# A change to a kernel

A Trainium2 kernel in raw Bass. Each change is traced through the code before it is run; then its result is given, and at the end why.

## The inputs

From the reference program:

~~~python
D_MODEL = 1024
BATCH = 1
SEQ = 1024
DEPTH = 2
GRID_W = 64
N_HEADS = 16
HEAD_DIM = D_MODEL // N_HEADS
NA_ROWS = 8
NA_COLS = 16
NA_QCOLS = NA_COLS
NA_KCOLS = 2 * NA_COLS
GQA_KV_HEADS = 4
GQA_GROUP = N_HEADS // GQA_KV_HEADS
Q_BLOCK = 128
ROPE_THETA = 10000.0
ROPE_PAIRS = HEAD_DIM // 4
N_GROUPS = 4
EXPERTS_PER_GROUP = 8
N_EXPERTS = N_GROUPS * EXPERTS_PER_GROUP
TOP_K = 2
D_EXPERT = D_MODEL // 2
MOE_BLOCK = 128
N_MIXERS = 2
N_NA_LAYERS = (DEPTH + 1) // 2
N_GQA_LAYERS = DEPTH // 2
DEEPNORM_ALPHA = (2 * DEPTH) ** 0.25
DEEPNORM_BETA = (8 * DEPTH) ** -0.25
ADA_INIT = 0.2
LN_EPS = 1e-5
RMS_EPS = 1e-6
DEPTH_2 = 1
CHUNK = 64
MLA_WIDTH = D_MODEL // 2
MLA_V_DIM = 64
MLA_HEADS = MLA_WIDTH // MLA_V_DIM
MLA_QK_NOPE = 64
MLA_QK_ROPE = 32
MLA_Q_RANK = D_MODEL // 4
MLA_KV_RANK = D_MODEL // 8
GDN_WIDTH = D_MODEL // 4
GDN_HEAD_DIM = 64
GDN_HEADS = GDN_WIDTH // GDN_HEAD_DIM
GDN_CONV = 4
POOL_WIDTH = D_MODEL - MLA_WIDTH - GDN_WIDTH
POOL_GROUPS = 4
def setup_inputs(seed=0):
    out = dict(first_inputs(seed))
    for name, value in second_inputs(seed + 1).items():
        if name != "x":
            out[name + "_2"] = value
    return out
def setup_inputs(seed=0):
    import zlib
    import numpy as np
    out = dict(_drawn_inputs(seed))
    spreads = {}
    factors = {'ada_b': 3.514,
     'na_rpb': 5.571,
     'gqa_q_norm': 8.0,
     'gqa_k_norm': 8.0,
     'moe_b_group': 5.332,
     'moe_b_expert': 4.68,
     'mla_q_norm_2': 8.0,
     'mla_kv_norm_2': 7.638,
     'gdn_a_log_2': 3.067,
     'gdn_out_norm_2': 19.689,
     'pool_scale_2': 10.57,
     'router_b_group_2': 28.07,
     'router_b_expert_2': 6.434}
    for name, (base, spread) in spreads.items():
        noise = np.random.default_rng([zlib.crc32(name.encode()), seed]).standard_normal(out[name].shape)
        drawn = base * np.exp(spread * noise) if base else spread * noise
        out[name] = __import__('jax').numpy.asarray(drawn.astype(out[name].dtype))
    for name, factor in factors.items():
        out[name] = (out[name] * factor).astype(out[name].dtype)
    return out
~~~

## The kernel

This version passes the check below. Parts that the changes do not touch are left out, as marked.

~~~python
import math
from contextlib import ExitStack
import numpy as np
import concourse.bass as bass
from concourse import mybir
P = 128
F32 = mybir.dt.float32
I32 = mybir.dt.int32
U32 = mybir.dt.uint32
ALU = mybir.AluOpType
ACT = mybir.ActivationFunctionType
AX = mybir.AxisListType
ds = bass.ds
S = 1024
D = 1024
TILES = S // P
GRID_W = 64
HEAD = 64
# ... lines 19 to 40 left out
    def sem(self, name):
        self.sems.append(self.nc.alloc_semaphore(f"{self.name}_{name}"))
        return self.sems[-1]
    def credit(self, pool, sems, source):
        spare = self.sb("spare", [1, 16])
        for sem in sems:
# ... lines 47 to 75 left out
def pair_attention(nc, name, qT, kT, v, oT, ident, ahead, *, heads, kv_heads):
    PAIRS, SHARE = heads // 2, heads // kv_heads
    UNITS, HALF = PAIRS * TILES, S // 2
    natural = oT.rearrange("p j (r g c) -> p j g r c", g=TILES, c=GRID_W // TILES)
    with Stage(nc, name) as st:
# ... lines 81 to 100 left out
        with st.block() as block:
# ... lines 102 to 107 left out
            def _(pe):
                def score(n):
                    j, t = n // TILES, n % TILES
                    for c in range(2):
                        for h in range(2):
                            half = slice(h * HEAD, (h + 1) * HEAD)
                            if c == 0 and n:
                                pe.wait_ge(p_ready, 2 * (n - 1) + h + 1)
                            last = pe.matmul(scores[h][:, c * HALF:(c + 1) * HALF], qT[half, j, t * P:(t + 1) * P],
                                             kT[half, 2 * j // SHARE, c * HALF:(c + 1) * HALF], start=True, stop=True)
# ... lines 118 to 156 left out
            def _(dve):
                def row_max(n):
                    dve.wait_ge(s_half, n + 1)
                    dve.tensor_reduce(parts[:, n % 2, 0:1], scores[0][:, 0:HALF], AX.X, ALU.max).then_inc(part_max, 1)
                    dve.wait_ge(s_ready, 2 * n + 1)
                    dve.tensor_reduce(parts[:, n % 2, 1:2], scores[0][:, HALF:], AX.X, ALU.max).then_inc(part_max, 1)
# ... lines 163 to 212 left out
def front(nc, name, a, w, mods, table, spread_table, keep, qT, kT, v, w_room):
    KC, CW, QW, RING, BANKS, LEAD = D // P, 512, 2048, 4, 4, 2
    QUARTERS = len(mods) * (6 * D // QW)
    STEPS, ITEMS = KC * (QUARTERS - 1), 48
    H, R, C = a["na_rpb"].shape[1:]
# ... lines 218 to 220 left out
    with Stage(nc, name) as st:
# ... lines 222 to 245 left out
        def quarter_of(q):
            weights, bias, which, dst = mods[q // 3]
            cols = slice(q % 3 * QW, (q % 3 + 1) * QW)
# ... lines 249 to 253 left out
        with st.block() as block:
# ... lines 255 to 310 left out
            def _(pe):
# ... lines 312 to 327 left out
                def by_channels(k, items):
                    pe.wait_ge(w0_in[k], 16)
                    pe.wait_ge(h_ready, k + 1)
                    for n in items:
# ... lines 332 to 378 left out
            def evacuate_item(eng, n, copy, scaled):
# ... lines 380 to 388 left out
                (scaled if c < 2 else copy)(dst, acc[n % BANKS][:, :]).then_inc(mm_cp[n % 2], 1)
# ... lines 390 to 403 left out
            def _(dve):
# ... lines 405 to 423 left out
                for k in range(KC):
                    pair = slice(2 * k, 2 * k + 2)
# ... lines 426 to 449 left out
def neighbour_pairs(nc, name, a, spread_table, qT, kT, v, flat, ident, raw, w_out, ahead, bias_room):
    H, PAIRS = 16, 8
    UNITS = PAIRS * TILES
    HALO = 3 * P
    with Stage(nc, name) as st:
# ... lines 455 to 480 left out
        with st.block() as block:
# ... lines 482 to 515 left out
            def _(pe):
                def score(n):
# ... lines 518 to 521 left out
                    for h in range(2):
                        half = slice(h * HEAD, (h + 1) * HEAD)
# ... lines 524 to 606 left out
            def _(act):
                copy = lambda o, i: act.activation(o, i, ACT.Copy)
                def exponentials(n):
                    cols = slice(0, keys(n)[1] * P)
# ... lines 611 to 630 left out
def last_norm(nc, name, x, given, alpha, x_out, pairs, gates, ident, x_room):
    HALF, DEEP = D // 2, 4
    with Stage(nc, name) as st:
# ... lines 634 to 642 left out
        scaled, y_done, z_done, summed, mean_done, warmed = (
            st.sem(n) for n in ("scaled", "y_done", "z_done", "summed", "mean_done", "warmed"))
        squared, eps_added, inv_done, root_done, centred, o_done = (
            st.sem(n) for n in ("squared", "eps_added", "inv_done", "root_done", "centred", "o_done"))
        with st.block() as block:
# ... lines 648 to 664 left out
            def _(pe):
                pe.wait_ge(scaled, 1)
                for t in range(TILES):
# ... lines 668 to 670 left out
                    for n in range(2):
                        for k, src in enumerate((first, second)):
                            last = pe.matmul(y[t % DEEP][:, n * HALF:(n + 1) * HALF], each[:, k, t], src[:, t, n * HALF:(n + 1) * HALF],
# ... lines 674 to 699 left out
            def _(dve):
# ... lines 701 to 715 left out
                def normed(t):
# ... lines 717 to 723 left out
                dve.tensor_tensor(each[:, :, :, :].rearrange("p k t q -> p (k t) q"), ident[:, :].unsqueeze(1).to_broadcast([P, 2 * TILES, P]),
                                  gates[:, :, :].rearrange("p k t -> p (k t)").unsqueeze(2).to_broadcast([P, 2 * TILES, P]), ALU.mult).then_inc(scaled, 1)
                for t in range(TILES + 2):
# ... lines 727 to 732 left out
                    if t >= 2:
                        normed(t - 2)
def norm_qkv(nc, name, x, given, alpha, x_out, pairs, gates, w, q_gain, k_gain, a, qT, kT, v, scale):
    KC, HALF, TURN, HQ, HK = D // P, D // 2, 2, 16, 4
    NH = HQ + HK
    W, QKW = w.shape[1], NH * HEAD
    GROUPS = W // 512
    FILLS = 5
    out_rows = x_out.rearrange("(r g c) n -> g r c n", g=TILES, c=GRID_W // TILES)
    with Stage(nc, name) as st:
        ident = a["kept_ident"]
        wt = st.sb("wt", [P, KC, W])
# ... lines 745 to 763 left out
        heads = lambda u: u.rearrange("p (h w) -> p h w", w=HEAD)
# ... lines 765 to 772 left out
        with st.block() as block:
# ... lines 774 to 841 left out
            def _(act):
# ... lines 843 to 854 left out
                def spread_qk(t):
                    cols = slice(t * P, (t + 1) * P)
# ... lines 857 to 923 left out
            def _(dve):
                step, shaped, turning = steps(dve, nv, 0), steps(dve, sd, 0), steps(dve, rv, 0)
                def combine(t):
# ... lines 927 to 931 left out
                    step(dve.bn_stats(bn[:, j, 0], z[:, j, 0:HALF]))
                    step(dve.bn_stats(bn[:, j, 1], z[:, j, HALF:]))
# ... lines 934 to 956 left out
                def rope(t):
                    u = qk[:, t % 2]
                    dve.wait_ge(squared, t + 1)
                    turning(dve.tensor_reduce(ms[:, :], heads(sq[:, :]), AX.X, ALU.add))
# ... lines 961 to 967 left out
                    for m, (h0, h1) in enumerate(parts):
                        last = dve.tensor_tensor(heads(u)[:, h0:h1], heads(u)[:, h0:h1], cos[:, m, t].unsqueeze(1).to_broadcast([P, h1 - h0, HEAD]), ALU.mult)
# ... lines 970 to 974 left out
                    dve.tensor_tensor(heads(out[:, 0:D]), heads(u)[:, 0:HQ], rn[:, 0:HQ].unsqueeze(2).to_broadcast([P, HQ, HEAD]), ALU.mult).then_inc(rope_done, 1)
                    for f in range(2):
                        last = dve.tensor_tensor(out[:, D:].rearrange("p (h f w) -> p h f w", f=2, w=HEAD)[:, :, f], heads(u)[:, HQ:],
                                                 rn[:, HQ:].unsqueeze(2).to_broadcast([P, HK, HEAD]), ALU.mult)
                    last.then_inc(rope_done, 1)
                def rope_last(m):
# ... lines 981 to 984 left out
                    last_step(dve.tensor_reduce(ms[:, h0:h1], heads(sq[:, h0 * HEAD:h1 * HEAD]), AX.X, ALU.add))
# ... lines 986 to 990 left out
                    last_step(dve.tensor_tensor(heads(u), heads(u), cos[:, m, LAST].unsqueeze(1).to_broadcast([P, h1 - h0, HEAD]), ALU.mult))
                    last_step(dve.tensor_tensor(u, u, turned_u, ALU.add))
                    dve.wait_ge(last_roots, m + 1)
                    if m == 0:
                        dve.wait_ge(turned, fills["qk", LAST - 1, 2] + 1)
                        dve.tensor_tensor(heads(out[:, 0:D]), heads(u), rn[:, 0:HQ].unsqueeze(2).to_broadcast([P, HQ, HEAD]), ALU.mult).then_inc(rope_done, 1)
                    else:
                        for f in range(2):
                            last = dve.tensor_tensor(out[:, D:].rearrange("p (h f w) -> p h f w", f=2, w=HEAD)[:, :, f], heads(u),
# ... lines 1000 to 1011 left out
def norm_mix(nc, name, x, given, alpha, x_out, pairs, gates, room, w, q_gain, kv_gain, w_uq, w_ukv, a, padded, qT, kT, v, scale, z_room):
    KC, HALF, TURN, MH, DK = D // P, D // 2, 2, 8, 96
    RQ, RKV, RR = 256, 128, 32
    LAT = RQ + RKV + RR
    W = w.shape[1]
    COLS = ((0, LAT), (LAT, LAT + 512), (LAT + 512, LAT + 1024), (LAT + 1024, W))
    GROUPS, UPS = len(COLS), 5
    proj = padded[GDN_TAPS - 1:, :]
    with Stage(nc, name) as st:
        ident = a["kept_ident"]
        wt = st.sb("wt", [P, KC, W])
# ... lines 1023 to 1031 left out
        pr, lat, latn, latT = st.sb("pr", [P, W - LAT]), spare.take([P, LAT]), st.sb("latn", [P, RQ + RKV + DK]), st.sb("latT", [P, 3, P])
# ... lines 1033 to 1053 left out
        with st.block() as block:
# ... lines 1055 to 1083 left out
            def _(pool):
                pool.memset(zero[:, :], 0.0).then_inc(zeroed, 1)
                pool.memset(latn[:, :], 0.0).then_inc(blank, 1)
                def spread_rope(t):
                    cols = slice(t * P, (t + 1) * P)
# ... lines 1089 to 1172 left out
            def _(act):
# ... lines 1174 to 1200 left out
                def spread_latents(t):
                    f = fills["lat", t, 0]
                    cols = slice(t * P, (t + 1) * P)
# ... lines 1204 to 1220 left out
                def keep_raised(t):
                    cols = slice(t * P, (t + 1) * P)
# ... lines 1223 to 1266 left out
            def _(dve):
                step, shaped, latent, turning = steps(dve, nv, 0), steps(dve, sd, 0), steps(dve, lv, 0), steps(dve, qv, 0)
                def combine(t):
# ... lines 1270 to 1274 left out
                    step(dve.bn_stats(bn[:, j, 0], z[:, j, 0:HALF]))
                    step(dve.bn_stats(bn[:, j, 1], z[:, j, HALF:]))
# ... lines 1277 to 1325 left out
def latent_attention(nc, name, qT, kT, v_dram, ident, ahead, *, heads, dk, taps, shifted, probs_room, held, keys):
    PAIRS = heads // 2
    UNITS = PAIRS * TILES
    TURN = 3
# ... lines 1330 to 1334 left out
    with Stage(nc, name) as st:
        v = st.sb("v", [P, TILES, heads * HEAD])
# ... lines 1337 to 1353 left out
        pre, mag, rel, lnp, gg, eb, beta, gc, kdf = (held["gates"][n] for n in GDN_GATES)
# ... lines 1355 to 1367 left out
        with st.block() as block:
# ... lines 1369 to 1452 left out
            def _(dve):
# ... lines 1454 to 1474 left out
                def gate_rates():
# ... lines 1476 to 1480 left out
                    setup(dve.reciprocal(beta[:, :, :], eb[:, :, :]))
# ... lines 1482 to 1484 left out
                def gate_decays():
                    dve.wait_ge(gate_p, 2)
                    setup(dve.tensor_tensor(flat(kdf), lasts, flat(gc), ALU.subtract))
# ... lines 1488 to 1554 left out
def out_norm(nc, name, weight_of, wr, given, x, alpha, x_out, h_out, keep, srcT, early, room, place=lambda k: k, x_room=None, z_room=None, x_tiles=TILES, side_room=None):
    KC, HALF, TURN = D // P, D // 2, 3
    R = wr.shape[2]
    gate, g, b, shift, scale = given
    with Stage(nc, name) as st:
# ... lines 1560 to 1571 left out
        SIDE = [slice(0, R), slice(P // 2, P // 2 + R)]
# ... lines 1573 to 1585 left out
        with st.block() as block:
# ... lines 1587 to 1609 left out
            def _(pe):
# ... lines 1611 to 1632 left out
                for t in range(TILES):
# ... lines 1634 to 1636 left out
                    for c, k in by_half if t == LAST else sorted(by_half, key=lambda v: v[1]):
                        last = pe.matmul(acc[t % 2][:, c * HALF:(c + 1) * HALF], srcT[:, place(k), t * P:(t + 1) * P],
                                         weight_of(k)[:, c * HALF:(c + 1) * HALF], start=k == 0, stop=k == KC - 1)
# ... lines 1640 to 1686 left out
            def _(dve):
# ... lines 1688 to 1700 left out
                def counted(t, c):
                    step(dve.bn_stats(bn[:, t % 2, c], z[:, t % 2, c * HALF:(c + 1) * HALF]))
                for t in range(TILES):
                    j = t % 2
                    if t == LAST:
                        if t in x_in:
                            dve.wait_ge(x_in[t], 16)
                        for c in range(2):
                            cols = slice(c * HALF, (c + 1) * HALF)
# ... lines 1710 to 1717 left out
                    else:
                        dve.wait_ge(mm_done, t + 1)
                        gated(t, slice(0, D))
# ... lines 1721 to 1723 left out
                        added(t, slice(0, D))
# ... lines 1725 to 1785 left out
        free, uses, before = [-1] * slots, [0] * slots, [None] * slots
# ... lines 1787 to 1797 left out
def mixture(nc, name, keep, bt, constants, h, wg, wu, wd, pairs, layer, row_table, gate_row, ahead, layout):
    F = wg.shape[-1]
    KC, FC = D // P, F // P
# ... lines 1801 to 1810 left out
    pins = slice(PINS[0], PINS[1] + 1, PINS[1] - PINS[0])
# ... lines 1812 to 1814 left out
    DEEP = 4 if layout.joint else 3
    ident, cst, raw, tok_id = (keep[n] for n in ("ident", "cst", "raw", "tok_id"))
    with Stage(nc, name) as st:
# ... lines 1818 to 1875 left out
        half = [slice(0, 4), slice(4, 8)]
# ... lines 1877 to 1886 left out
        def pieces(n):
            parts = layout.blocks[n][1]
            size = min(P if width == P else width & -width for _, _, width in parts)
            return [(r, slice(row + s, row + s + size)) for r, row, width in parts for s in range(0, width, size)]
# ... lines 1891 to 1899 left out
        def cols(e):
            return slice(e * 512, (e + 1) * 512)
        at = {}
        with st.block() as block:
# ... lines 1904 to 2185 left out
            def _(pe):
# ... lines 2187 to 2199 left out
                def list_pins():
                    for i in range(PINNED):
                        pe.wait_ge(d, at[f"pin{i}"])
                    for t in range(T):
                        for i in range(PINNED):
                            part = slice(i * HALF_P, (i + 1) * HALF_P)
# ... lines 2206 to 2399 left out
GDN_H = 4
GDN_W = GDN_H * HEAD
GDN_TAPS = 4
GDN_GATES = ("pre", "mag", "rel", "lnp", "gg", "eb", "beta", "gc", "kdf")
GDN_HELD = {"early": [11776], "z": [TILES, GDN_W], "square": [6, P], "small": [8, 64], "ab": [TILES, 2 * GDN_H], "al": [GDN_H], "dtb": [GDN_H], "og": [64]}
def gdn_loads(held, padded, first, first_ab, first_z, conv_w, a_log, dt_bias, out_gain, a):
    W, H = GDN_W, GDN_H
    early = held["early"]
    loads = [(held["ab"][:, :, :], rows(padded[GDN_TAPS - 1:, first_ab:first_ab + 2 * H])), (held["al"][:, :], a_log.partition_broadcast(P)),
             (held["dtb"][:, :], dt_bias.partition_broadcast(P)), (held["square"][:, :, :], a["gdn_square"]), (held["small"][:, :, :], a["gdn_small"]),
             (held["og"][:, :], out_gain.partition_broadcast(P)), (held["z"][:, :, :], rows(padded[GDN_TAPS - 1:, first_z:first_z + W]))]
    for s in range(GDN_TAPS):
        loads.append((early[:, 6144 + s * 3 * W:6144 + (s + 1) * 3 * W], conv_w[s].partition_broadcast(P)))
        for t in range(2):
            at = (t * GDN_TAPS + s) * 3 * W
            loads.append((early[:, at:at + 3 * W], padded[t * P + s:(t + 1) * P + s, first:first + 3 * W]))
# ... lines 2416 to 2420 left out
def gdn_views(held, flat):
    W = GDN_W
    early = held["early"]
    xt = early[:, 0:2 * GDN_TAPS * 3 * W].rearrange("p (j s n) -> p j s n", j=2, s=GDN_TAPS)
    cw = early[:, 6144:6144 + GDN_TAPS * 3 * W].rearrange("p (s n) -> p s n", s=GDN_TAPS)
    acc = early[:, 9216:9216 + 6 * W].rearrange("p (j n) -> p j n", j=2)
    homes = [flat[:, t * 3 * W:(t + 1) * 3 * W] for t in range(5)] + [acc[:, 0], acc[:, 1], xt[:, 1, 0]]
    return xt, cw, homes
def gdn(nc, name, padded, first, a, mixT, room, flat_room, held, past_keys, keys, dec, pooled, w_pool, ahead, kq_room):
    H, W = GDN_H, GDN_W
    G, STEPS = len(POOL_WINDOWS), TILES // 2
    HALF = TILES // 2
    LEVELS = 6
    N = 2 * TILES
    C = 64
    with Stage(nc, name) as st:
# ... lines 2437 to 2439 left out
        sq = early[:, 10752:10752 + 4 * W].rearrange("p (j n) -> p j n", j=2)
# ... lines 2441 to 2445 left out
        qkv = mid[:, :].rearrange("p (t n) -> p t n", t=TILES)
        X, XT, tt = (mid[:, n * 2048:(n + 1) * 2048].rearrange("p (n w) -> p n w", w=C) for n in range(3))
        osq = mid[:, 0:2048].rearrange("p (t n) -> p t n", t=TILES)
        KQT = keys[:, 0:4096].rearrange("p (n w) -> p n w", w=2 * C)
        kT = keys[:, 4096:6144].rearrange("p (n w) -> p n w", w=P)
        e = [keys[:, n * 2048:(n + 1) * 2048].rearrange("p (n w) -> p n w", w=C) for n in range(2)]
        glI = keys[:, 4096:6144].rearrange("p (n h w) -> p n h w", n=N, h=2)
        kb = sb("kb", [P, TILES, W])
        res = kb
        qd = sb("qd", [P, TILES, W])
        VR, KQ = Room(flat_room).take([P, TILES * H, 2 * C]), kq_room.rearrange("p (n w) -> p n w", w=2 * C)
        dec, at = dec.rearrange("p (n w) -> p n w", w=C), past_keys[:, 6:8, :].rearrange("p h (n w) -> p (h n) w", w=C)
        diag = at
        CUM, LAST, SAME, MINUS, LAST0 = range(5)
        past = past_keys[:, :, :].rearrange("p h s -> p (h s)")
        pp = past[:, 2048:4096].rearrange("p (t n) -> p t n", t=TILES)
        band = past[:, 4096:5632].rearrange("p (d g s) -> p d g s", d=3, g=G)
        pw = past[:, 5632:5632 + G // 2 * C].rearrange("p (a n) -> p a n", n=C)
        psc = past[:, 5760:5760 + G // 2]
        pdT = past[:, 6144:7168].rearrange("p (j n) -> p j n", j=2)
        ident = a["kept_ident"]
        ident2, upper, masks = small[:, 0], small[:, 1], small[:, 2:]
        beta, gc, kdf = (held["gates"][n] for n in ("beta", "gc", "kdf"))
        eg, nbe = (sb(n, [P, TILES, H]) for n in ("eg", "nbe"))
        glx = early[:, 6144:6144 + 2 * TILES * H].rearrange("p (c n) -> p c n", c=2)
        spot = lambda n, size: room[:, :, :].rearrange("p t n -> p (t n)")[:, n * TILES * H:(n + size) * TILES * H].rearrange("p (t h) -> p t h", t=TILES)
        ms, inv, rn = (spot(2 * n, 2) for n in range(3))
        ms2, inv2, rn2 = (spot(n, 1) for n in range(6, 9))
        ps = st.ps("ps", [P, 8, 512])
        su_v, su_a, su_p, dec_ready, gl_ready, z_ready = (st.sem(n) for n in ("su_v", "su_a", "su_p", "dec_ready", "gl_ready", "z_ready"))
        silu_done, squared, summed = (st.sem(n) for n in ("silu_done", "squared", "summed"))
        inv_ready, rn_ready, normed, kb_ready, scaled = (st.sem(n) for n in ("inv_ready", "rn_ready", "normed", "kb_ready", "scaled"))
        turned, turns_copied, atqk_done, at_ready, qk_ready = (st.sem(n) for n in ("turned", "turns_copied", "atqk_done", "at_ready", "qk_ready"))
        pair = lambda n: [st.sem(f"{n}{f}") for f in range(2)]
        e_ready, t_done, tt_ready, x_done, xt_done, x_ready, xt_ready = (
            pair(n) for n in ("e_ready", "t_done", "tt_ready", "x_done", "xt_done", "x_ready", "xt_ready"))
        uw_done, uw_v, uw_a, mq_done, mt_ready, qt_ready = (pair(n) for n in ("uw_done", "uw_v", "uw_a", "mq_done", "mt_ready", "qt_ready"))
        s_done, s_ready = pair("s_done"), pair("s_ready")
        kq_slot, mq_slot, b_done, within_done, qs_slot, inner_ready, o_ready = (
            st.sem(n) for n in ("kq_slot", "mq_slot", "b_done", "within_done", "qs_slot", "inner_ready", "o_ready"))
        res_turned = [st.sem(f"res_turned{f}") for f in range(2)]
        pool_in, ahead_in, pd_done, pd_cp, pm_done, pm_scaled = (
            st.sem(n) for n in ("pool_in", "ahead_in", "pd_done", "pd_cp", "pm_done", "pm_scaled"))
        o_done, o_sq, o_sum, o_inv, o_rn, o_scaled, out_ready = (
            st.sem(n) for n in ("o_done", "o_sq", "o_sum", "o_inv", "o_rn", "o_scaled", "out_ready"))
        flat = lambda v: v.rearrange("p t h -> p (t h)")
        wide = lambda v, n=C: v.unsqueeze(2).to_broadcast([P, v.shape[1], n])
        each = lambda v, n: v.unsqueeze(1).to_broadcast([P, n, C])
        heads = lambda v: v.rearrange("p t (h w) -> p t h w", w=C)
        per_head = lambda v, f: v[:, HALF * f:HALF * (f + 1)].unsqueeze(3).to_broadcast([P, HALF, H, C])
        items = lambda f: slice(16 * f, 16 * f + 16)
        by_head = lambda v: v.rearrange("p (t h) w -> p t h w", h=H)
        half = lambda c: slice(c * C, (c + 1) * C)
        def banks(b, n, w):
            return ps[:, b:b + n].rearrange("p b s -> p (b s)").rearrange("p (n w) -> p n w", w=w)
        T_BANK, X_BANK = (0, 2), (4, 6)
        TURN_BANK = {"k": ((0, 3), (6, 7)), "q": ((2, 5), (0, 3)), "kb": ((1, 4), (2, 1))}
        KQ_BANK = (4, 0)
        out_tiles = (0, 1, 4, 5), (2, 3, 6, 7)
        mix_part = lambda f, g: mixT[:, 2 * f + 1].rearrange("p (b a n) -> p b a n", b=2, a=2)[:, :, g]
        turned_bank = lambda f, g: 4 + g + 2 * f
        with st.block() as block:
            @block.sync
            def _(sp):
# ... lines 2510 to 2524 left out
                    sp.dma_start(dst, src).then_inc(ahead_in, 16)
                sp.wait_ge(ahead_in, 16 * (len(after_uw) + len(after_mt) + len(after_mq)))
            @block.vector
            def _(dve):
                setup = steps(dve, su_v, 0)
                def negative_keys():
                    dve.wait_ge(su_a, 3)
                    setup(dve.scalar_tensor_tensor(nbe[:, :, :], eg[:, :, :], -1.0, beta[:, :, :], ALU.mult, ALU.mult))
                def last_decay(c):
                    dve.wait_ge(su_a, 3)
                    for hp in range(2):
                        part = glx[half(hp), c].rearrange("p (t g h) -> p t g h", t=TILES, g=2)[:, :, :, hp]
                        for g in range(2):
                            dve.tensor_tensor(glI[half(hp), c:N:2, g], small[half(hp), 0].unsqueeze(1).to_broadcast([C, TILES, C]),
                                              part[:, :, g].unsqueeze(2).to_broadcast([C, TILES, C]), ALU.mult).then_inc(gl_ready, 1)
                def sums(t):
                    if t:
                        dve.wait_ge(squared, t)
                    dve.tensor_reduce(ms[:, t], sq[:, t % 2].rearrange("p (h w) -> p h w", w=C), AX.X, ALU.add).then_inc(summed, 1)
                def normalise(f):
                    t = slice(HALF * f, HALF * f + HALF)
                    dve.wait_ge(summed, HALF * (f + 1))
                    dve.tensor_scalar(ms[:, t], ms[:, t], RMS_EPS, None, ALU.add).then_inc(inv_ready, 1)
                    dve.wait_ge(inv_ready, 2 * f + 1)
                    dve.reciprocal(inv[:, t], ms[:, t]).then_inc(inv_ready, 1)
                def norm_keys(f):
                    t = slice(HALF * f, HALF * f + HALF)
                    v = heads(qkv[:, t, 0:2 * W])
                    dve.wait_ge(rn_ready, 2 * f + 2)
# ... lines 2554 to 2571 stand in the diff
                        dve.wait_ge(dec_ready, 4)
                    dve.wait_ge(atqk_done, f + 1)
                    dve.tensor_tensor(at[:, it], banks(KQ_BANK[f], 4, P)[:, :, 0:C], dec[:, it], ALU.mult).then_inc(at_ready, 1)
                    dve.tensor_tensor(KQ[:, it, C:2 * C], banks(KQ_BANK[f], 4, P)[:, :, C:2 * C], dec[:, it], ALU.mult).then_inc(qk_ready, 1)
                def level_input(lv, f):
                    it = items(f)
                    dve.tensor_tensor(e[lv % 2][:, it], at[:, it], each(masks[:, lv], 16), ALU.mult).then_inc(e_ready[f], 1)
                for t in range(TILES):
                    sums(t)
                    if t % HALF == HALF - 1:
# ... lines 2582 to 2592 stand in the diff
                    level_input(0, f)
                for lv in range(LEVELS):
                    for f in range(2):
                        it = items(f)
                        if lv == 0:
                            dve.wait_ge(e_ready[f], 1)
                            dve.tensor_tensor(XT[:, it], each(ident2, 16), e[0][:, it], ALU.subtract).then_inc(xt_ready[f], 1)
                            dve.wait_ge(t_done[f], 1)
                            dve.tensor_tensor(X[:, it], each(ident2, 16), banks(T_BANK[f], 2, C), ALU.subtract).then_inc(x_ready[f], 1)
                        else:
                            if lv < LEVELS - 1:
                                dve.wait_ge(x_done[f], lv)
                                dve.tensor_tensor(X[:, it], X[:, it], banks(X_BANK[f], 2, C), ALU.subtract).then_inc(x_ready[f], 1)
                            dve.wait_ge(xt_done[f], lv)
                            dve.tensor_tensor(XT[:, it], XT[:, it], banks(T_BANK[f], 2, C), ALU.subtract).then_inc(xt_ready[f], 1)
                        if lv + 1 < LEVELS:
                            level_input(lv + 1, f)
                    if 1 <= lv <= 2:
                        last_decay(lv - 1)
                for f in range(2):
                    dve.wait_ge(uw_done[f], 1)
                    for b in range(2):
                        n = 4 * f + b
                        dve.tensor_copy(UW[:, 4 * n:4 * n + 4].rearrange("p n w -> p (n w)"), ps[:, n]).then_inc(uw_v[f], 1)
                dve.wait_ge(gl_ready, 8)
                for f in range(2):
                    dve.wait_ge(mq_done[f], 1)
                    for m in range(2):
                        if m:
                            dve.wait_ge(qt_ready[f], 1)
                        b = 4 * f + 2 * m
                        dve.tensor_tensor(MT[:, 4 * b:4 * b + 8], banks(b, 2, P)[:, :, 0:C],
                                          glI[:, 2 * b:2 * b + 4].rearrange("p n h w -> p (n h) w"), ALU.add).then_inc(mt_ready[f], 1)
                for n in range(N - 1):
                    dve.wait_ge(s_done[0], n + 1)
                    dve.tensor_copy(states[:, n + 1, 0], ps[:, n % 2, 0:C]).then_inc(s_ready[0], 1)
                for g in range(2):
                    o = ps[:, 4 + g:8:2].rearrange("p b (n w) -> p b n w", w=C)
# ... lines 2631 to 2657 left out
            def _(act):
                setup = steps(act, su_a, 0)
                def spread_decays():
                    setup(act.activation(eg[:, :, :], gc[:, :, :], ACT.Exp))
                    setup(act.activation(kdf[:, :, :], kdf[:, :, :], ACT.Exp))
# ... lines 2663 to 2666 left out
                        act.wait_ge(su_p, 2 + b)
                        act.activation(dec[:, 8 * b:8 * b + 8], banks(4 + b, 1, C), ACT.Exp).then_inc(dec_ready, 1)
                def roots(f):
                    t = slice(HALF * f, HALF * f + HALF)
                    act.wait_ge(inv_ready, 2 * f + 2)
                    act.activation(rn[:, t, 0:H], inv[:, t, 0:H], ACT.Sqrt, scale=1.0 / C).then_inc(rn_ready, 1)
                    act.activation(rn[:, t, H:2 * H], inv[:, t, H:2 * H], ACT.Sqrt).then_inc(rn_ready, 1)
                def copy_turns(f):
                    fills = [(kind, m) for kind in ("k", "q", "kb") for m in range(2)]
                    for i, (kind, m) in enumerate(fills):
                        k0, bank = 8 * f + 4 * m, TURN_BANK[kind][f][m]
                        act.wait_ge(turned, 6 * f + i + 1)
                        if kind == "k":
                            act.activation(kT[:, k0:k0 + 4].rearrange("p n w -> p (n w)"), ps[:, bank], ACT.Copy).then_inc(turns_copied, 1)
                        else:
                            part = slice(C, 2 * C) if kind == "q" else slice(0, C)
                            act.activation(KQT[:, 2 * k0:2 * k0 + 8, part], banks(bank, 1, C), ACT.Copy).then_inc(turns_copied, 1)
                def silu(t):
                    act.activation(qkv[:, t], homes[t], ACT.Silu).then_inc(silu_done, 1)
                    act.wait_ge(silu_done, t)
                    if t >= 2:
                        act.wait_ge(summed, t - 1)
                    act.activation(sq[:, t % 2], qkv[:, t, 0:2 * W], ACT.Square).then_inc(squared, 1)
                for t in range(1, TILES):
                    silu(t)
                roots(0)
                roots(1)
                spread_decays()
                decays()
                copy_turns(0)
                copy_turns(1)
                act.activation(z[:, :, :], z[:, :, :], ACT.Silu).then_inc(z_ready, 1)
                act.wait_ge(z_ready, 1)
                for lv in range(1, LEVELS):
                    for f in range(2):
                        act.wait_ge(t_done[f], lv + 1)
                        act.activation(tt[:, items(f)], banks(T_BANK[f], 2, C), ACT.Copy).then_inc(tt_ready[f], 1)
                for f in range(2):
                    act.wait_ge(uw_done[f], 1)
                    for b in range(2, 4):
                        n = 4 * f + b
                        act.activation(UW[:, 4 * n:4 * n + 4].rearrange("p n w -> p (n w)"), ps[:, n], ACT.Copy).then_inc(uw_a[f], 1)
                for f in range(2):
                    act.wait_ge(mq_done[f], 1)
                    for m in (1, 0):
                        if m == 0:
                            act.wait_ge(mt_ready[f], 1)
                        b = 4 * f + 2 * m
                        act.activation(QT[:, 4 * b:4 * b + 8], banks(b, 2, P)[:, :, C:2 * C], ACT.Copy).then_inc(qt_ready[f], 1)
                for n in range(N - 1):
                    act.wait_ge(s_done[1], n + 1)
                    act.activation(states[:, n + 1, 1], ps[:, 2 + n % 2, 0:C], ACT.Copy).then_inc(s_ready[1], 1)
                    if n % 4 == 3 or n == N - 2:
                        b = n // 4
                        act.wait_ge(within_done, 8 * (b + 1))
                        act.activation(res[:, 2 * b:2 * b + 2].rearrange("p t n -> p (t n)"), ps[:, 4 + b], ACT.Copy).then_inc(inner_ready, 1)
                def out_squares(g):
                    act.wait_ge(o_ready, 3 + 2 * g)
                    parts = lambda v: v.rearrange("p (b a t) n -> p b a (t n)", b=2, a=2)[:, :, g]
                    act.activation(parts(osq), parts(res), ACT.Square).then_inc(o_sq, 1)
                def out_roots(g):
                    group = lambda v: v.rearrange("p (b a t) h -> p b a (t h)", b=2, a=2)[:, :, g]
                    act.wait_ge(o_sum, 3 * g + 3)
                    act.activation(group(rn2), group(inv2), ACT.Sqrt).then_inc(o_rn, 1)
                def copy_means(u):
                    act.wait_ge(pd_done, u + 1)
                    if u >= 2:
                        act.wait_ge(pm_done, u - 1)
                    act.activation(pdT[:, u % 2], ps[:, u % 2], ACT.Copy).then_inc(pd_cp, 1)
                def scale_pooled(u):
                    act.wait_ge(pm_done, u + 1)
                    for j in range(G // 2):
                        last = act.activation(mixT[:, 5 + 2 * j, 2 * u * P:(2 * u + 2) * P], ps[:, 2 + u % 2, 2 * P * j:2 * P * (j + 1)],
                                              ACT.Copy, scale=psc[:, j:j + 1])
                    last.then_inc(pm_scaled, 1)
                out_squares(0)
                act.wait_ge(pool_in, 16 * 5)
                copy_means(0)
                copy_means(1)
                out_roots(0)
                scale_pooled(0)
                copy_means(2)
                scale_pooled(1)
                out_squares(1)
                copy_means(3)
                out_roots(1)
                scale_pooled(2)
                scale_pooled(3)
                for g in range(2):
                    act.wait_ge(res_turned[1], g + 1)
# ... lines 2757 to 2762 stand in the diff
                                   each(og[:, :], TILES * H), ALU.mult).then_inc(z_ready, 1)
            @block.tensor
            def _(pe):
                for c in range(2):
                    last = pe.matmul(ps[:, 2, c * TILES * H:(c + 1) * TILES * H], square[:, LAST0 + c], flat(gc[:, :, :]), start=True, stop=True)
                last.then_inc(su_p, 1)
                for b in range(4):
                    it = slice(8 * b, 8 * b + 8)
                    pe.matmul(ps[:, 4 + b], square[:, SAME], diag[:, it].rearrange("p n w -> p (n w)"), start=True, stop=False)
                    pe.matmul(ps[:, 4 + b], square[:, MINUS], wide(flat(gc[:, :, :])[:, it]), start=False, stop=False)
                    pe.matmul(ps[:, 4 + b], ident[:, :], each(upper, 8), start=False, stop=True).then_inc(su_p, 1)
                def turn(f):
                    pe.wait_ge(normed, f + 1)
                    if f:
                        pe.wait_ge(dec_ready, 4)
                    else:
                        pe.wait_ge(su_a, 3)
                    for kind, src in (("k", qkv[:, :, W:2 * W]), ("q", qkv[:, :, 0:W]), ("kb", kb[:, :, :])):
                        if kind == "q" and f == 0:
                            pe.wait_ge(dec_ready, 2)
                        if kind == "kb":
                            pe.wait_ge(kb_ready, f + 1)
                        for m in range(2):
                            if f and kind != "k":
                                pe.wait_ge(turns_copied, {"q": 1, "kb": 3}[kind] + (2 * m if kind == "kb" else m))
                            for i in range(4):
                                t, g = HALF * f + 2 * m + i // 2, i % 2
                                last = pe.transpose(ps[:, TURN_BANK[kind][f][m], i * P:(i + 1) * P], src[:, t, g * P:(g + 1) * P], ident[:, :])
                            last.then_inc(turned, 1)
                def scores(f):
                    pe.wait_ge(turns_copied, 12 if f else 8)
                    for slot in range(4):
                        if slot >= 2:
                            pe.wait_ge(kq_slot, 4 * f + slot - 1)
                        for g in range(2):
                            for c in range(2):
                                for hp in range(2):
                                    b = (slot + 2 * hp) % 4
                                    n = (HALF * f + b) * 2 + g
                                    h = 2 * g + hp
                                    last = pe.matmul(ps[half(c), KQ_BANK[f] + b, h * P:(h + 1) * P], kT[half(hp), n, half(c)], KQT[half(hp), 2 * n + c],
                                                     start=True, stop=True)
                        last.then_inc(kq_slot, 1)
                    pe.wait_ge(kq_slot, 4 * f + 4)
                    pe.sem_inc(atqk_done, 1)
                def product(f, base, left, right):
                    for i in range(16):
                        for c in range(2):
                            n = 16 * f + i
                            last = pe.matmul(ps[half(c), base + i // 8, i % 8 * C:(i % 8 + 1) * C], left[half(c), n],
                                             right[half(c)] if right is ident2 else right[half(c), n], start=True, stop=True)
                    return last
                turn(0)
                turn(1)
                scores(0)
                scores(1)
                pe.wait_ge(at_ready, 2)
                pe.wait_ge(qk_ready, 2)
                for lv in range(LEVELS):
                    for f in range(2):
                        pe.wait_ge(e_ready[f], lv + 1)
                        if lv:
                            pe.wait_ge(x_ready[f], lv)
                            pe.wait_ge(xt_ready[f], lv)
                        product(f, T_BANK[f], e[lv % 2], X if lv else ident2).then_inc(t_done[f], 1)
                    for f in range(2):
                        if lv:
                            pe.wait_ge(tt_ready[f], lv)
                            if lv < LEVELS - 1:
                                product(f, X_BANK[f], XT, tt).then_inc(x_done[f], 1)
                            product(f, T_BANK[f], tt, XT).then_inc(xt_done[f], 1)
                for f in range(2):
                    pe.wait_ge(xt_ready[f], LEVELS)
                pe.wait_ge(scaled, 8)
                for f in range(2):
                    for b in range(4):
                        for h in range(H):
                            for c in range(2):
                                n = 16 * f + 4 * b + h
                                last = pe.matmul(ps[half(c), 4 * f + b, h * P:(h + 1) * P], XT[half(c), n], VR[half(c), n], start=True, stop=True)
                    last.then_inc(uw_done[f], 1)
                for f in range(2):
                    pe.wait_ge(uw_v[f], 2)
                    pe.wait_ge(uw_a[f], 2)
                    for slot in range(4):
                        if slot >= 2:
                            pe.wait_ge(mq_slot, 4 * f + slot - 1)
                        for g in range(2):
                            tiles = [(c, hp, HALF * f + (slot + 2 * c) % 4, 2 * g + hp) for hp in range(2) for c in range(2)]
                            for c, hp, t, h in tiles:
                                col = (2 * c + g) * P
                                pe.matmul(ps[half(hp), t, col:col + P], UW[half(c), 4 * t + h, C:2 * C], KQ[half(c), 4 * t + h], start=True, stop=False)
                            for c, hp, t, h in tiles:
                                col = (2 * c + g) * P
                                last = pe.matmul(ps[half(hp), t, col + C:col + P], qd[half(c), t, h * C:(h + 1) * C], ident2[half(c)],
                                                 start=False, stop=True)
                        last.then_inc(mq_slot, 1)
                    pe.wait_ge(mq_slot, 4 * f + 4)
                    pe.sem_inc(mq_done[f], 1)
                def written(n):
                    t, c = n // 2, n % 2
                    for g in range(2):
                        for hp in range(2):
                            h = 2 * g + hp
                            last = pe.matmul(ps[half(hp), 2 * g + n % 2, 0:C], KQ[half(c), 4 * t + h, 0:C], UW[half(c), 4 * t + h, 0:C],
                                             start=True, stop=n == 0)
                    last.then_inc(b_done, 1)
                inside = [(b, t2, h) for b in range(4) for t2 in range(2) for h in range(H)]
                def within(k):
                    b, t2, h = inside[k]
                    for c in range(2):
                        n = 4 * (2 * b + t2) + h
                        last = pe.matmul(ps[half(c), 4 + b, (4 * t2 + h) * C:(4 * t2 + h + 1) * C], KQ[half(c), n, C:2 * C], UW[half(c), n, 0:C],
# ... lines 2876 to 3037 left out
def stages(nc, a, out, keep):
# ... lines 3039 to 3081 left out
    with nc.sbuf_tensor("v1", [P, TILES, KVH * HEAD], F32) as v1:
        norm_qkv(nc, "n1", x1, behind, alpha, x2, shared["pairs"], keep["gates"], a["gqa_w_qkv"][0],
                 a["gqa_q_norm"][0], a["gqa_k_norm"][0], a, q1T, k1T, v1, HEAD ** -0.5)
        with nc.sbuf_tensor("o1T", [P, D // P, S], F32) as o1T:
            with nc.sbuf_tensor("w1", [P, D // P, D], F32) as w1:
                given, wr = norm_rows(lasting, R)
                pair_attention(nc, "gqa", q1T, k1T, v1, o1T, keep["ident"],
                               [(w1[:, :, :], a["gqa_w_o"][0].rearrange("(c p) n -> p c n", p=P))] +
                               norm_loads(given, wr, mod1, 2, a["ln_g"][1, 0], a["ln_b"][1, 0], mod1, 3, a["w_router"][1]), heads=16, kv_heads=KVH)
# ... lines 3091 to 3094 left out
    RQ, RKV, RR, MH, NOPE = 256, 128, 32, 8, 64
    AT_GDN = RQ + RKV + RR
# ... lines 3097 to 3104 left out
    with nc.sbuf_tensor("mixT", [P, D // P, S], F32) as mixT:
        k2 = spread[:, 0:8192].rearrange("p (h s) -> p h s", h=MH)
        if True:
# ... lines 3108 to 3110 left out
            with ExitStack() as around:
                past_values = Room(keep["flat"][:, 4096:])
                held = {n: past_values.take([P] + GDN_HELD[n]) for n in ("square", "small", "ab", "og")}
                held.update({n: around.enter_context(nc.sbuf_tensor(f"gdn_{n}", [P] + shape, F32)) for n, shape in GDN_HELD.items() if n not in held})
                held["gates"] = {n: around.enter_context(nc.sbuf_tensor(f"gdn_{n}", [P, TILES, GDN_H], F32)) for n in GDN_GATES}
                held["ea"] = around.enter_context(nc.sbuf_tensor("gdn_ea", [P, GDN_H], F32))
                latent_attention(nc, "mla", mixT, k2T, v2, keep["ident"],
                                 gdn_loads(held, padded, AT_GDN, AT_AB, AT_Z, a["gdn_conv_2"][0], a["gdn_a_log_2"][0], a["gdn_dt_bias_2"][0], a["gdn_out_norm_2"][0], a),
                                 heads=MH, dk=NOPE + RR, taps=gdn_views(held, keep["flat"]), shifted=(padded, AT_GDN), probs_room=top, held=held, keys=k2)
                keys, dec = (around.enter_context(nc.sbuf_tensor(f"gdn_{n}", [P, size], F32)) for n, size in (("keys", 6144), ("dec", 2048)))
# ... lines 3121 to 3131 left out
def kernel(**inputs):
# ... lines 3133 to 3147 left out
    for name, value in {**inputs, **host_constants()}.items():
# ... lines 3149 to 3155 left out
~~~

## The check

Each version is built for the chip and then run in the instruction-level simulator with its race detector on. The run must end, and the outputs must be finite and agree with the reference within bounds. A version can fail by a data race, a semaphore race, a deadlock, NaN or inf, wrong values, a read of memory that it has not written, or a refusal by the build. The simulator fills memory that was never written with NaN and refuses most reads of bytes that still belong to an earlier tile. The race detector takes semaphore waits and drains, with what follows from them, as order. Queue order serves between TensorE's matmuls and transposes, except in the row-tile case below; on another engine it does not order a compute instruction's write after an earlier compute instruction's read, whatever the distance. It also counts as data races, when nothing orders them, two engines on one PSUM bank and 32-partition quadrant, reads included; two matmuls from different row tiles of one tiling mode into one bank and quadrant; and two Pool instructions in which different Q7 cores both read or both write the same 16 partitions, the cores being counted from each operand's start partition. A wait on an engine's compute instruction covers its earlier compute instructions. Most reads of SBUF or PSUM bytes last written under another tensor's name are refused, padding included.

## Change 1, to the kernel above

~~~diff
--- before.py
+++ after.py
@@ -2554,18 +2554,6 @@
                     dve.tensor_tensor(v, v, rn[:, t].unsqueeze(3).to_broadcast([P, HALF, 2 * H, C]), ALU.mult).then_inc(normed, 1)
                     dve.wait_ge(normed, f + 1)
                     dve.tensor_tensor(heads(kb[:, t]), heads(qkv[:, t, W:2 * W]), per_head(beta, f), ALU.mult).then_inc(kb_ready, 1)
-                def scale_values(f):
-                    t, it = slice(HALF * f, HALF * f + HALF), items(f)
-                    k_, v_ = (heads(qkv[:, t, n * W:(n + 1) * W]) for n in range(1, 3))
-                    dve.tensor_tensor(by_head(VR[:, it, 0:C]), v_, per_head(beta, f), ALU.mult).then_inc(scaled, 1)
-                    if f == 0:
-                        negative_keys()
-                    dve.tensor_tensor(by_head(VR[:, it, C:2 * C]), k_, per_head(nbe, f), ALU.mult).then_inc(scaled, 1)
-                def scale_rest(f):
-                    t, it = slice(HALF * f, HALF * f + HALF), items(f)
-                    q_, k_ = (heads(qkv[:, t, n * W:(n + 1) * W]) for n in range(2))
-                    dve.tensor_tensor(heads(qd[:, t]), q_, per_head(eg, f), ALU.mult).then_inc(scaled, 1)
-                    dve.tensor_tensor(by_head(KQ[:, it, 0:C]), k_, per_head(kdf, f), ALU.mult).then_inc(scaled, 1)
                 def decayed(f):
                     it = items(f)
                     if f == 0:
@@ -2582,11 +2570,8 @@
                         normalise(t // HALF)
                 norm_keys(0)
                 norm_keys(1)
-                scale_values(0)
-                scale_rest(0)
-                scale_values(1)
+                negative_keys()
                 decayed(0)
-                scale_rest(1)
                 decayed(1)
                 dve.wait_ge(at_ready, 2)
                 for f in range(2):
@@ -2757,6 +2742,24 @@
                     act.activation(mix_part(1, g), ps[:, turned_bank(1, g)].rearrange("p (b n) -> p b n", b=2), ACT.Copy)
             @block.gpsimd
             def _(pool):
+                def scale_values(f):
+                    t, it = slice(HALF * f, HALF * f + HALF), items(f)
+                    k_, v_ = (heads(qkv[:, t, n * W:(n + 1) * W]) for n in range(1, 3))
+                    pool.wait_ge(normed, f + 1)
+                    pool.tensor_tensor(by_head(VR[:, it, 0:C]), v_, per_head(beta, f), ALU.mult).then_inc(scaled, 1)
+                    if f == 0:
+                        pool.wait_ge(su_v, 1)
+                    pool.tensor_tensor(by_head(VR[:, it, C:2 * C]), k_, per_head(nbe, f), ALU.mult).then_inc(scaled, 1)
+                def scale_rest(f):
+                    t, it = slice(HALF * f, HALF * f + HALF), items(f)
+                    q_, k_ = (heads(qkv[:, t, n * W:(n + 1) * W]) for n in range(2))
+                    if f == 0:
+                        pool.wait_ge(su_a, 3)
+                    pool.tensor_tensor(heads(qd[:, t]), q_, per_head(eg, f), ALU.mult).then_inc(scaled, 1)
+                    pool.tensor_tensor(by_head(KQ[:, it, 0:C]), k_, per_head(kdf, f), ALU.mult).then_inc(scaled, 1)
+                for f in range(2):
+                    scale_values(f)
+                    scale_rest(f)
                 pool.wait_ge(z_ready, 1)
                 pool.wait_ge(uw_done[0], 1)
                 pool.tensor_tensor(heads(z[:, :, :]).rearrange("p t h w -> p (t h) w"), z[:, :, :].rearrange("p t (h w) -> p (t h) w", w=C),
~~~

### Trace

1. The diff, hunk by hunk.
   - Hunk 1 deletes `scale_values` and `scale_rest` from the vector block. They read `qkv`, `beta`, `nbe`, `eg` and `kdf`, write `VR`, `qd` and `KQ[..., 0:C]`, and increment `scaled`.
   - Hunk 2 changes the vector calls. `negative_keys()` now follows `norm_keys(1)`, and the four scale calls around `decayed(0)` are gone.
   - Hunk 3 defines both helpers on gpsimd, with waits on `normed`, `su_v` and `su_a`, and runs them for f = 0 and 1 ahead of `pool.wait_ge(z_ready, 1)`.

2. Count of `scaled`. Each f gives two increments in `scale_values` and two in `scale_rest`, so the total is 8. The tensor engine has `pe.wait_ge(scaled, 8)` before the `XT`/`VR` products, so 8 is reached exactly. All eight now come from Pool. The PE reads of `VR`, and later of `qd` and `KQ`, stay behind this wait.

3. Engine legality. `VR`, `qd`, `KQ`, `qkv`, `beta`, `nbe`, `eg` and `kdf` are all SBUF. The Trainium skill's GPSIMD engine reference says that Pool cannot touch PSUM, and no operand here is PSUM. Every operand starts at partition 0 and spans 128, so core k keeps its own 16 partitions in all eight instructions. The Q7 overlap rule is not touched.

4. Are the inputs ready for Pool?
   - `qkv` q and k columns: `norm_keys(f)` ends its in-place multiply with `.then_inc(normed, 1)`, and Pool waits for `normed` >= f + 1. For f = 0 tiles 0-3 are covered, and for f = 1 tiles 4-7.
   - `qkv` v columns: ACT's `silu(t)` writes them. `norm_keys` waits for `rn_ready` 2f + 2, which comes from `roots`, issued after every `silu`. A wait on an engine's compute instruction covers its earlier compute instructions, so `normed` carries these writes too.
   - `nbe`: `negative_keys` is the first printed `setup` on the vector engine, with `steps(dve, su_v, 0)`. Pool waits for `su_v` >= 1 before the first use, and f = 1 comes after that.
   - `eg` and `kdf`: `setup` steps 1 and 2 of ACT. Pool waits for `su_a` >= 3 in `scale_rest(0)`.
   - `beta` is read by DVE in `norm_keys` with no new producer.
   No input is read early.

5. Could the move deadlock? DVE reaches `negative_keys` after `norm_keys(1)` and waits for `su_a` 3. ACT gets there after `roots(1)`, whose `inv_ready` 4 is given by `normalise(1)`, issued before either `norm_keys`. Pool's `su_v` wait follows from that. PE's `turn(0)` needs `normed` 1 and `su_a` 3, and `turn(1)` needs `dec_ready` 4, which hangs on `su_p` and ACT. None of these waits for Pool. The `scaled` wait of PE sits after the levels, and Pool's own waits before its eight operations are on DVE and ACT semaphores. No cycle appears.

6. Do Pool's outputs land on bytes still in use?
   - `VR` lies in `flat_room`, and the first five `homes` are in `flat`. ACT's `silu` reads of the homes precede `rn_ready`, hence `normed`, so the first Pool write to `VR` is ordered after them.
   - `KQ[..., 0:C]` from Pool and `KQ[..., C:2 * C]` from `decayed` are disjoint columns.
   - `qd` has its own tensor.
   These writes are ordered as far as printed lines show.

7. Who overwrites what Pool now reads? The layout gives
   `qkv = mid[:, :].rearrange("p (t n) -> p t n", t=TILES)` and
   `X, XT, tt = (mid[:, n * 2048:(n + 1) * 2048]... for n in range(3))`.
   With W = 256 a tile row of `qkv` is 768 elements and eight rows make 6144. X is elements 0-2047, XT 2048-4095 and tt 4096-6143. The three therefore share every byte with `qkv`. In numbers, `qkv` tile 3 is 2304-3071, in XT; tile 4 is 3072-3839, in XT; tiles 0 and 1 are in X; tiles 6 and 7 are in tt.

8. Question: does any wait hold the first XT write until Pool has finished reading? The DVE sequence after the change is `norm_keys(1)`, `negative_keys()`, `decayed(0)`, `decayed(1)`, `wait_ge(at_ready, 2)`, `level_input(0, 0)`, `level_input(0, 1)`, and then at lv = 0, f = 0 `dve.wait_ge(e_ready[f], 1)` followed by `dve.tensor_tensor(XT[:, it], ...)`.
   - `decayed(f)` waits for `dec_ready` 4 (ACT) and `atqk_done` f + 1 (PE).
   - PE's `atqk_done` follows `kq_slot`, `turns_copied`, `turned`, `normed` and `kb_ready`. These come from PE, ACT and DVE.
   - `at_ready` and `e_ready` are increments of DVE itself.
   No item in that chain is incremented by Pool.
   In the old code the scale reads were DVE instructions issued before `decayed(1)`, so the DVE wait for `at_ready` 2 covered their completion. The removed block took that cover with it.

9. First trip in bytes. XT for f = 0 is items 0-15, elements 2048-3071 of `mid`, which is `qkv` tile 2 from column 512 plus tile 3. Pool's `scale_values(0)` and `scale_rest(0)` read v, k and q of tile 3 there. XT for f = 1 is 3072-4095, tiles 4 and part of 5, read by Pool's f = 1 operations. X for f = 0 is 0-1023, tile 0 and part of tile 1, written after `t_done[0]` 1 from PE, whose `product` waits for `at_ready`, `qk_ready` and `e_ready`, all from DVE. No Pool event lies on that path either.

10. Middle and last trips. ACT writes `tt[:, items(f)]` from lv = 1 after `t_done[f]` >= 2. PE's chain there is `x_ready`, `xt_ready` and `e_ready`, all DVE. tt covers tiles 5.33-8, which Pool reads at f = 1. The sole consumer of `scaled` printed is `pe.wait_ge(scaled, 8)`, after all six levels, so it closes nothing. Lines left out in the vector block come after these writes.

11. Could timing stand in for order? Pool does eight two-input operations of 1024 elements per partition. The Trainium skill's GPSIMD page measures about 2.6 cycles per element, so each is over 2 µs. DVE meanwhile waits for turns and scores. An actual overlap may or may not occur, but the detector counts only semaphores and drains. A read on Pool and a write on DVE of the same bytes with no such path is unordered on every schedule.

12. Weighing. The counts, operands and producers hold, and no deadlock or unwritten read arises. What remains is a write-after-read conflict in `mid`: Pool's reads of `qkv` against DVE's writes of XT and X and ACT's writes of tt. It stands on every schedule. Corrupted `VR`, `qd` or `KQ` values would be a later effect of the same fault. The forecast is a report of a data race.

Verdict before the run: it fails with a data race (chance of passing: 4 in 100).

### Result

The version failed with a data race.

~~~text
RaceCondition: Single-core race (core 0)
WRITE(keep_ahead) without proper synchronization with prior op READ(keep_ahead) which is Pool instruction #432, but this WRITE is only synchronized with Pool instructions through #428.
Prior Instruction I-24950 :  PL TensorTensor out=[dt.float32@keep_ahead_set+8192:[[12288, 128], [128, 16], [1, 64]]] in=[dt.float32@keep_ahead_set+256:[[12288, 128], [768, 4], [1, 256]], dt.float32@gdn_kdf_set:[[32, 128], [1, 16], [0, 64]]] op=AluOpType.mult  update:S[gdn_scaled]++1
Current Instruction I-24616 : DVE TensorTensor wait:S[gdn_e_ready0]>=1 out=[dt.float32@keep_ahead_set+2048:[[12288, 128], [1, 1024]]] in=[dt.float32@keep_flat_set+4864:[[5504, 128], [0, 16], [1, 64]], dt.float32@gdn_keys_set:[[6144, 128], [1, 1024]]] op=AluOpType.subtract  update:S[gdn_xt_ready0]++1
~~~

## Trying a fix

Steps 7 and 8 found it: Pool #432, in `scale_rest(0)`, reads k at `keep_ahead_set+256`; DVE's XT write at +2048 overlaps tile 3, synchronized only through #428. Waiting for `scaled` 8 before the levels also covers X and, through PE, ACT's `tt`.

~~~diff
--- before.py
+++ after.py
@@ -2577,4 +2577,5 @@
                 for f in range(2):
                     level_input(0, f)
+                dve.wait_ge(scaled, 8)
                 for lv in range(LEVELS):
                     for f in range(2):
~~~

Pool gives exactly eight increments, so the wait orders all its `qkv` reads before the XT and X writes, and `xt_ready` carries that through PE to ACT's first `tt` write. Pool needs only `normed`, `su_v` and `su_a`, all given earlier, so no deadlock arises. A wait for 4 at f = 0 would leave `tt` exposed. The left-out room layout and sync loads are the remaining risk. Chance of passing: 91 in 100.

The patched version passed the check.

The passing run confirms that one wait on `scaled` removes the reported race and brings no deadlock; the patched version was not run on a chip. The patch cures the fault with more order than needed. `XT[:, it]` at f = 0 overlaps only reads covered by count 4, yet it waits for all eight Pool scalings, so their f = 1 half is ordered before the first XT and X writes, which do not touch its bytes. Waiting for 4 before XT at f = 0 and for 8 only before XT at f = 1 would not be enough: PE's second `t_done[0]` does not need `xt_ready[1]`, so ACT's first `tt` write would still need order after count 8.

## Why change 1 failed

The rule is the check's: only waits and drains, with what follows from them, order two engines. Before the change the scale reads were DVE instructions ahead of `decayed(1)`, so `dve.wait_ge(at_ready, 2)` covered them.

The Trainium skill's architecture page calls unsynchronised concurrent access to the same memory a real hazard, so a chip could scale overwritten keys. Whether the timing would do so was not run.

The trace in hindsight. Steps 7 to 9 decided it: the overlay of `mid`, the missing Pool link, and XT at 2048-3071 over tile 3.

Step 4 is false in "ACT's `silu(t)` writes them": the printed loop is `range(1, TILES)`, so tiles 1-7 only, and tile 0's writer is not printed. The ordering of tile 0's v columns thus rested on left-out lines. The third `su_a` step is likewise unprinted.

The failing run stopped at XT, so the X and `tt` conflicts of steps 9 and 10 were not reported. The patched version orders both through its one wait: X by DVE itself, `tt` by way of `xt_ready` and `t_done`.

To carry over. When work moves from one engine to another, list the conflicting accesses to every buffer it reads or writes, earlier and later, aliased views such as `X` over `qkv` included. For each one on another engine, find the wait or drain that orders the two, directly or through other engines. For a later writer of a buffer that the moved work reads, that order must start from the moved read itself or from a later instruction of its new engine.
